# A change to a kernel

A Trainium2 kernel in raw Bass for eight cores. Each change is traced through the code before it is run; then its result is given, and at the end why.

## The inputs

From the reference program:

~~~python
D_MODEL = 1024
BATCH = 8
SEQ = 2048
DEPTH = 4
FOX_HEAD_DIM = 64
FOX_WIDTH = D_MODEL // 2
N_FOX_HEADS = FOX_WIDTH // FOX_HEAD_DIM
CONV_WIDTH = D_MODEL // 2
CONV_KERNEL = 3
N_MEM_HEADS = 4
MEM_HEAD_DIM = 128
MEM_WIDTH = N_MEM_HEADS * MEM_HEAD_DIM
MEM_TOKENS = 256
D_FF = -(-(8 * D_MODEL) // (3 * 256)) * 256
Q_BLOCK = 128
EPS = 1e-6
IN_SPLITS = (FOX_WIDTH, FOX_WIDTH, FOX_WIDTH, N_FOX_HEADS, CONV_WIDTH, CONV_WIDTH, CONV_WIDTH, D_MODEL, D_MODEL)
IN_WIDTH = sum(IN_SPLITS)
kernel_name = "fox_shortconv_gated_hybrid"
def setup_inputs(seed: int = 0) -> dict:
    key = jax.random.key(seed)
    ks = jax.random.split(key, 24)
    L, D = DEPTH, D_MODEL
    def w(k, shape, fan_in):
        return jax.random.normal(k, shape, jnp.float32) * (fan_in ** -0.5)
    def gain(k, shape):
        return 1.0 + 0.05 * jax.random.normal(k, shape, jnp.float32)
    return {
        "x": jax.random.normal(ks[0], (BATCH, SEQ, D), jnp.float32),
        "mem": jax.random.normal(ks[1], (BATCH, MEM_TOKENS, D), jnp.float32),
        "norm_mix": gain(ks[2], (L, D)),
        "w_in": w(ks[3], (L, D, IN_WIDTH), D),
        "b_f": 2.0 + 0.5 * jax.random.normal(ks[4], (L, N_FOX_HEADS), jnp.float32),
        "q_gain": gain(ks[5], (L, FOX_HEAD_DIM)),
        "k_gain": gain(ks[6], (L, FOX_HEAD_DIM)),
        "conv_w": w(ks[7], (L, CONV_KERNEL, CONV_WIDTH), CONV_KERNEL),
        "w_up_a": w(ks[8], (L, FOX_WIDTH, D), FOX_WIDTH),
        "w_up_b": w(ks[9], (L, CONV_WIDTH, D), CONV_WIDTH),
        "w_o": w(ks[10], (L, D, D), 2 * D),
        "norm_mem_q": gain(ks[11], (L, D)),
        "norm_mem_kv": gain(ks[12], (L, D)),
        "w_cq": w(ks[13], (L, D, MEM_WIDTH), D),
        "w_ckv": w(ks[14], (L, D, 2 * MEM_WIDTH), D),
        "cq_gain": gain(ks[15], (L, MEM_HEAD_DIM)),
        "ck_gain": gain(ks[16], (L, MEM_HEAD_DIM)),
        "w_co": w(ks[17], (L, MEM_WIDTH, D), MEM_WIDTH),
        "norm_ffn": gain(ks[18], (L, D)),
        "w_gu": w(ks[19], (L, D, 2 * D_FF), D),
        "w_down": w(ks[20], (L, D_FF, D), D_FF),
    }
~~~

## The kernel

This version passes the check below. Parts that the changes do not touch are left out, as marked.

~~~python
import numpy as np
import ml_dtypes
from contextlib import ExitStack
import concourse.bass as bass
import concourse.mybir as mybir
from concourse.bass_utils import run_bass_kernel_spmd
F32 = mybir.dt.float32
BF16 = mybir.dt.bfloat16
AF = mybir.ActivationFunctionType
ALU = mybir.AluOpType
D = 1024
T = 2048
DEPTH = 4
NB = 8
MEMT = 256
DFF = 2816
NCH = DFF // 128
EPS = 1e-6
NEG = -30000.0
ENGS = ("pe", "act", "dve", "pool", "sp")
class Res:
    __slots__ = ("w", "r", "tw", "tr", "live")
    def __init__(self):
        self.w = None
        self.r = {}
        self.tw = 0.0
        self.tr = 0.0
        self.live = None
class Op:
    __slots__ = ("eng", "fn", "deps", "signal", "dma_sem", "val", "clock")
    def __init__(self, eng, fn, dma_sem):
        self.eng = eng
        self.fn = fn
        self.deps = []
        self.signal = False
        self.dma_sem = dma_sem
        self.val = None
        self.clock = None
    def key(self):
        return self.dma_sem if self.dma_sem is not None else self.eng
class Sched:
    def __init__(self):
        self.all = []
        self.dma_keys = []
        self.last_dma = {}
        self.dma_eng = {}
# ... lines 47 to 77 left out
    def emit(self, nc, es, final_waits=()):
# ... lines 79 to 111 left out
        for e in ENGS:
            sems[e] = es.enter_context(nc.semaphore("sem_" + e))
        for k in self.dma_keys:
            sems[k] = es.enter_context(nc.semaphore("dsem_" + k))
# ... lines 116 to 123 left out
        block = es.enter_context(nc.Block())
        engobj = {"pe": "tensor", "act": "scalar", "dve": "vector", "pool": "gpsimd", "sp": "sync"}
        def make(e):
            def body(eng):
                for o, picked in plan[e]:
# ... lines 129 to 133 left out
                    elif o.signal:
                        ins.then_inc(sems[e], 1)
                if e == "sp":
                    for d in final_waits:
                        eng.wait_ge(sems[d.key()], real[id(d)])
            return body
        for e in ENGS:
            getattr(block, engobj[e])(make(e))
class Tile:
    __slots__ = ("ap", "lo", "hi", "rs", "name")
    def __init__(self, ap, lo, hi, name):
        self.ap = ap
        self.lo = lo
        self.hi = hi
        self.rs = lo + hi
        self.name = name
class Pool:
    def __init__(self, items):
        self.free = list(items)
    def get(self):
        best = min(self.free, key=lambda t: max(max(r.tw, r.tr) for r in t.rs))
        self.free.remove(best)
        return best
    def put(self, t):
        self.free.append(t)
    def t_avail(self):
        return min(max(max(r.tw, r.tr) for r in t.rs) for t in self.free)
class U:
    __slots__ = ("eng", "ev", "rd", "take", "space")
    def __init__(self, eng, ev=(), rd=(), take=(), space=()):
        self.eng = eng
        self.ev = ev
        self.rd = rd
        self.take = take
        self.space = space
class Thread:
    __slots__ = ("gen", "prio", "u", "name", "group", "slack")
    def __init__(self, gen, prio, name, group, slack):
        self.group = group
        self.slack = slack
        self.gen = gen
        self.prio = prio
        self.name = name
        self.u = None
def flat(xs):
    out = []
    for x in xs:
        if isinstance(x, Res):
            out.append(x)
        elif isinstance(x, Tile):
            out.extend(x.rs)
        else:
            out.extend(flat(x))
    return out
def _host_consts():
    cb = np.zeros((128, 14 * 128), np.float32)
    cb[:, 0:128] = np.eye(128)
    s = np.arange(128)[:, None]
    t = np.arange(128)[None, :]
    cb[:, 128:256] = np.where(s <= t, 0.0, NEG)
    cb[:64, 256:320] = 1.0 / 64
    cb[64:, 320:384] = 1.0 / 64
    cb[:, 384:512] = 1.0 / 128
    cb[:, 512:640] = 1.0 / 1024
    cb[:, 640:768] = 1.0
    for h in range(8):
        base = 64 if h % 2 == 0 else 0
        q0 = 768 + (h // 2) * 128 + base
        k0 = 768 + (4 + h // 2) * 128 + base
        for j, r in enumerate((h, 32 + h, 64 + h)):
            cb[r, q0 + j] = -1.0
            cb[r, k0 + 3 + j] = 1.0
        for j in range(3):
            cb[96, q0 + 3 + j] = 1.0
            cb[96, k0 + j] = 1.0
    return cb.astype(ml_dtypes.bfloat16)
PV_GMIX, PV_GMQ, PV_GMKV, PV_GFFN = 0, 32, 64, 96
PV_QG, PV_KG, PV_CQG, PV_CKG = 128, 132, 136, 140
PV_CONV = 144
PV_BF = 192
PV_N = 196
def _host_pvec(inp):
    pv = np.zeros((128, PV_N), np.float32)
    p = np.arange(128)
    for l in range(DEPTH):
        for k in range(8):
            pv[:, PV_GMIX + l * 8 + k] = inp["norm_mix"][l, k * 128 + p]
            pv[:, PV_GMQ + l * 8 + k] = inp["norm_mem_q"][l, k * 128 + p]
            pv[:, PV_GMKV + l * 8 + k] = inp["norm_mem_kv"][l, k * 128 + p]
            pv[:, PV_GFFN + l * 8 + k] = inp["norm_ffn"][l, k * 128 + p]
        pv[:, PV_QG + l] = inp["q_gain"][l, p % 64]
        pv[:, PV_KG + l] = inp["k_gain"][l, p % 64]
        pv[:, PV_CQG + l] = inp["cq_gain"][l, p]
        pv[:, PV_CKG + l] = inp["ck_gain"][l, p]
        for i in range(3):
            for c in range(4):
                pv[:, PV_CONV + (l * 3 + i) * 4 + c] = inp["conv_w"][l, i, c * 128 + p]
        for base in (0, 32, 64):
            pv[base:base + 8, PV_BF + l] = inp["b_f"][l]
    return pv
P_Q, P_K, P_V, P_Z, P_GB, P_GC, P_GA, P_GBM = 0, 4, 8, 12, 16, 20, 24, 32
P_UP, P_WO, P_CQ, P_CK, P_CV, P_CO = 40, 48, 56, 60, 64, 68
P_G, P_U, P_DN = 72, 94, 116
P_N = 140
PARTS = ((0, 7), (7, 7), (14, 8))
def _host_weights(inp):
    wp = np.zeros((DEPTH, P_N, 128, 8, 128), np.float32)
    wf = np.zeros((DEPTH, 128, 8, 96), np.float32)
    def put(l, p, w, k0=0):
        k = w.shape[0] // 128
        n = w.shape[1] // 128
        wp[l, p:p + n, :, k0:k0 + k, :] = w.reshape(k, 128, n, 128).transpose(2, 1, 0, 3)
    for l in range(DEPTH):
        wi = inp["w_in"][l]
        put(l, P_Q, wi[:, 0:512])
        put(l, P_K, wi[:, 512:1024])
        put(l, P_V, wi[:, 1024:1536])
        put(l, P_Z, wi[:, 1544:2056])
        put(l, P_GB, wi[:, 2056:2568])
        put(l, P_GC, wi[:, 2568:3080])
        put(l, P_GA, wi[:, 3080:4104])
        put(l, P_GBM, wi[:, 4104:5128])
        put(l, P_UP, inp["w_up_a"][l])
        put(l, P_UP, inp["w_up_b"][l], 4)
        put(l, P_WO, inp["w_o"][l])
        put(l, P_CQ, inp["w_cq"][l])
        put(l, P_CK, inp["w_ckv"][l])
        co = inp["w_co"][l].reshape(4, 128, 4, 2, 128)
        wp[l, P_CO:P_CO + 4] = co.transpose(2, 1, 3, 0, 4).reshape(4, 128, 8, 128)
        put(l, P_G, inp["w_gu"][l][:, :DFF])
        put(l, P_U, inp["w_gu"][l][:, DFF:])
        for i, (c0, n) in enumerate(PARTS):
            put(l, P_DN + 8 * i, inp["w_down"][l][c0 * 128:(c0 + n) * 128])
        fw = wi[:, 1536:1544].reshape(8, 128, 8).transpose(1, 0, 2)
        for base in (0, 32, 64):
            wf[l, :, :, base:base + 8] = fw
    return wp.reshape(DEPTH, P_N, 128, 1024), wf.reshape(DEPTH, 128, 768)
B_KV = 0
NKV = 8
KVB = 3584
B_MG = 0
B_CO = 16384
B_QM = 24576
B_Q = 28672
NQ = 3
B_AO = B_Q + NQ * 2048
B_XT = B_AO + 8192
B_KM = B_XT + 4096
B_VM = B_KM + 2048
B_AT = B_VM + 2048
NAT = 16
B_WS = B_AT + NAT * 1024
NWS = 6
B_WF = B_WS + NWS * 2048
NWF = 4
RB_BYTES = B_WF + NWF * 2048
GR = 512
FFN_US = 226.0
MIX_US = (290.0, 345.0)
PACE = 0.85
NS = 2.0
KV_AT = (2, 3, 4, 5)
def build(nl=DEPTH):
    nc = bass.Bass("TRN2", target_bir_lowering=False)
    x_d = nc.dram_tensor("x", [128, 4, 8, 512], F32, kind="ExternalInput").ap()
    mem_d = nc.dram_tensor("mem", [128, 4, 512], F32, kind="ExternalInput").ap()
    cbf_d = nc.dram_tensor("cbf", [128, 14 * 128], BF16, kind="ExternalInput").ap()
    pv_d = nc.dram_tensor("pvec", [128, PV_N], F32, kind="ExternalInput").ap()
    wp_d = nc.dram_tensor("wp", [DEPTH, P_N, 128, 1024], F32, kind="ExternalInput").ap()
    wf_d = nc.dram_tensor("wf", [DEPTH, 128, 768], F32, kind="ExternalInput").ap()
    out_d = nc.dram_tensor("out", [128, 4, 8, 512], F32, kind="ExternalOutput").ap()
    mn_d = nc.dram_tensor("memn", [128, 4, 512], F32).ap()
    kv_d = nc.dram_tensor("kvs", [4, 2, 128, KVB // 2], BF16).ap()
    es = ExitStack()
    with es:
        def sb(name, shape, dt):
            return es.enter_context(nc.sbuf_tensor(name, shape, dt))
        hT = sb("hT", [128, 4, 8, 512], F32)
        uT = sb("uT", [128, 4, 8, 512], BF16)
        RB = sb("RB", [128, RB_BYTES // 2], BF16)
        cbf = sb("cbf_s", [128, 14 * 128], BF16)
        pv = sb("pv_s", [128, PV_N], F32)
        pv2 = sb("pv2_s", [128, 16], F32)
        wfr = sb("wfr", [128, 8, 96], BF16)
        sm_t = sb("small", [128, 16], F32)
        cc_t = sb("ccar", [128, 8], F32)
        sq_t = [sb(f"sq{i}", [128, 512], BF16) for i in range(3)]
        f32_t = [sb(f"f32_{i}", [128, 514], F32) for i in range(6)]
        pt_t = [sb(f"pt{i}", [128, 512], BF16) for i in range(4)]
        ps_t = [es.enter_context(nc.psum_tensor(f"ps{i}", [128, 512], F32)) for i in range(8)]
        S = Sched()
        clk = {e: 0.0 for e in ENGS}
        def one(t, name):
            return Tile(t, [Res()], [Res()], name)
        banks = Pool([Tile(t, [Res()], [], f"ps{i}") for i, t in enumerate(ps_t)])
        sqp = Pool([one(t, f"sq{i}") for i, t in enumerate(sq_t)])
        f32p = Pool([one(t, f"f32_{i}") for i, t in enumerate(f32_t)])
        ptp = Pool([one(t, f"pt{i}") for i, t in enumerate(pt_t)])
        grl = [Res() for _ in range(RB_BYTES // GR)]
        grh = [Res() for _ in range(RB_BYTES // GR)]
        H = [[one(hT[:, tb, k, :], f"h{k}_{tb}") for tb in range(4)] for k in range(8)]
        UT = [[one(uT[:, tb, k, :], f"u{k}_{tb}") for tb in range(4)] for k in range(8)]
        r_const, r_pv2, r_wfr, r_carry, r_mn = Res(), Res(), Res(), Res(), [Res() for _ in range(4)]
        r_cc = [Res() for _ in range(4)]
        r_kvd = [[Res() for _ in range(2)] for _ in range(4)]
        IDENT = cbf[:, 0:128]
        MASKB = cbf[:, 128:256]
        BD64 = cbf[:, 256:384]
        ONES128 = cbf[:, 384:512]
        ONESD = cbf[:, 512:640]
        ONE1 = cbf[:, 640:768]
        EPSC = pv2[:, 12:13]
        def pcol(c):
            return pv[:, c:c + 1]
        fired = set()
        threads = []
        def fire(*name):
            fired.add(name)
        cur = [None]
        spent = {}
        def spawn(gen, prio, name="", group=None, slack=0.06):
            was = cur[0]
            th = Thread(gen, prio, name, group if group is not None else was.group if was else None, slack)
            step(th)
            cur[0] = was
        def step(th):
            cur[0] = th
            try:
                th.u = next(th.gen)
                if th not in threads:
                    threads.append(th)
            except StopIteration:
                if th in threads:
                    threads.remove(th)
        def prio(th):
# ... lines 369 to 374 left out
            return 0.5 if done < PACE * lead else th.prio
        def room(off, n):
            return all(r.live is None for r in grl[off // GR:(off + n) // GR])
        def start_of(u):
            t = clk["pe"] if u.eng == "pe" else 0.0
            for x in flat(u.rd() if callable(u.rd) else u.rd):
                t = max(t, x.tw)
            for p, n in u.take:
                t = max(t, p.t_avail())
            return t
        def may(u):
# ... lines 386 to 388 left out
            for p, n in u.take:
                if len(p.free) < n:
                    return False
            for off, n in u.space:
                if not room(off, n):
                    return False
            return True
        def run():
            while threads:
# ... lines 398 to 413 left out
                step(pick)
        def tile(off, nbytes, name, shape=None, dt=None):
            g = slice(off // GR, (off + nbytes + GR - 1) // GR)
            t = Tile(None, grl[g], grh[g], name)
            for r in t.rs:
                assert r.live is None, (name, r.live)
                r.live = name
            ap = RB[:, off // 2:(off + nbytes) // 2]
            t.ap = ap
            return t
        def drop(t):
            for r in t.rs:
                assert r.live == t.name, (t.name, r.live)
                r.live = None
# ... lines 428 to 442 left out
        LAT = {"pe": 0.25, "act": 0.1, "dve": 0.1, "pool": 0.1, "sp": 0.1}
        def A(eng, meth, reads, writes, n=512, **kw):
            rs, ws = flat(reads), flat(writes)
            t = clk[eng]
            for r in rs:
                t = max(t, r.tw)
            for w in ws:
                t = max(t, w.tw if eng != "pe" else 0.0, w.tr)
            o = S.op(eng, (meth, kw), reads=rs, writes=ws)
            end = t + span_of(eng, meth, n, kw)
            if eng == "pe" and cur[0] is not None and cur[0].group is not None:
                g = cur[0].group
                spent[g] = spent.get(g, 0.0) + span_of(eng, meth, n, kw)
            clk[eng] = end
            for r in rs:
                r.tr = max(r.tr, end)
            for w in ws:
                w.tw = end + LAT[eng]
                w.tr = 0.0
            return o
        def DMA(eng, key, reads, writes, mb=0.5, **kw):
            rs, ws = flat(reads), flat(writes)
            t = clk[eng]
            for r in rs:
                t = max(t, r.tw)
            for w in ws:
                t = max(t, w.tw, w.tr)
            o = S.op(eng, ("dma_start", kw), reads=rs, writes=ws, dma_sem=key)
            clk[eng] = t + 0.9
            clk["dma"] = max(clk.get("dma", 0.0), t) + mb * 5.0
            for r in rs:
                r.tr = max(r.tr, clk["dma"] + 2.0)
            for w in ws:
                w.tw = clk["dma"] + 2.0
                w.tr = 0.0
            return o
        def mm(bank, out, lhsT, rhs, start, stop, reads, n=512):
            A("pe", "matmul", reads, [bank], n=n, out=out, lhsT=lhsT, rhs=rhs, start=start, stop=stop)
        def proj(bank, w, wap, acts, nk):
            for k in range(nk):
                mm(bank, bank.ap[:, :], wap(k), acts[k].ap, k == 0, k == nk - 1, [w, acts[k]])
        def ln_exp(src, reads, dst, scale, bias=None, p=slice(0, 128), n=512):
            kw = {} if bias is None else {"bias": bias}
            rd = reads if bias is None else list(reads) + [r_pv2]
            A("act", "activation", rd, [dst], n=n, out=dst.ap[p, 0:n], in_=src, func=AF.Ln, **({"scale": 1.0} if bias is not None else {}), **kw)
            A("act", "activation", [dst], [dst], n=n, out=dst.ap[p, 0:n], in_=dst.ap[p, 0:n], func=AF.Exp, scale=scale)
        slots = {}
        def load(key, p, off, nb=2048):
            t = tile(off, nb, f"w{key}_{p}")
            DMA("pool", f"w{off}", [], [t], mb=0.4 * nb / 2048, out=t.ap, in_=wp_d[key[0], p][:, 0:nb // 2])
            t.ap = t.ap.rearrange("p (k c) -> p k c", c=128)
            slots[key, p] = t
            fire("w", key, p)
        def W(key, p):
            t = slots[key, p]
            return t, (lambda k: t.ap[:, k, :])
        def unload(key, p):
            drop(slots.pop((key, p)))
        def ring(seq, base, n):
            for i, (key, p, nb) in enumerate(seq):
                off = base + (i % n) * 2048
                yield U("pool", space=[(off, 2048)])
                load(key, p, off, nb)
# ... lines 506 to 518 left out
        def ffn_pieces():
            out = []
            for part, (c0, n) in enumerate(PARTS):
                out += [("gu", part, c) for c in range(c0 + (1 if part else 0), c0 + n)]
                if part < 2:
                    out.append(("gu", part + 1, PARTS[part + 1][0]))
                out += [("dn", part, m) for m in range(8)]
            return out
        def ffn_panels(key):
            seq = []
            for what, part, i in ffn_pieces():
                if what == "gu":
                    seq += [(key, P_G + i, 2048), (key, P_U + i, 2048)]
                else:
                    seq.append((key, P_DN + 8 * part + i, PARTS[part][1] * 256))
            return seq
        def norm_T(l, tb, gbase, ev, name):
            bank = None
            for k in range(8):
# ... lines 538 to 542 left out
                yield U("pe", rd=[sq])
                mm(bank, bank.ap[:, :], ONESD, sq.ap[:, :], k == 0, k == 7, [sq, r_const])
                sqp.put(sq)
            yield U("act", rd=[bank], take=[(f32p, 1)])
            rstd = f32p.get()
            ln_exp(bank.ap[:, :], [bank], rstd, -0.5, bias=EPSC)
            banks.put(bank)
            for k in range(8):
                yield U("dve", rd=[rstd])
                t = UT[k][tb]
                A("dve", "scalar_tensor_tensor", [H[k][tb], rstd, r_const], [t],
                  out=t.ap, in0=H[k][tb].ap, scalar=pcol(gbase + k), in1=rstd.ap[:, 0:512], op0=ALU.mult, op1=ALU.mult)
            f32p.put(rstd)
            fire(name, l, tb)
        def sigmoid(bank, t):
            A("act", "activation", [bank], [t], out=t.ap[:, 0:512], in_=bank.ap[:, :], func=AF.Exp, scale=-1.0)
            A("act", "activation", [t, r_pv2], [t], out=t.ap[:, 0:512], in_=t.ap[:, 0:512], func=AF.Ln, bias=pv2[:, 13:14], scale=1.0)
            A("act", "activation", [t], [t], out=t.ap[:, 0:512], in_=t.ap[:, 0:512], func=AF.Exp, scale=-1.0)
        def resid(bank, m, tb):
            A("dve", "tensor_tensor", [bank, H[m][tb]], [H[m][tb]], out=H[m][tb].ap, in0=bank.ap[:, :], in1=H[m][tb].ap, op=ALU.add)
            banks.put(bank)
        class Blocks:
            def __init__(self):
                self.held = set()
            @property
            def free(self):
                return [b for b in range(NKV) if b not in self.held and room(B_KV + b * KVB, KVB)]
            def when(self, b):
                g = slice((B_KV + b * KVB) // GR, (B_KV + (b + 1) * KVB) // GR)
                return max(max(r.tw, r.tr) for r in grl[g] + grh[g])
            def get(self):
                b = min(self.free, key=self.when)
                self.held.add(b)
                return b
            def t_avail(self):
                return min(self.when(b) for b in self.free)
        kvb = Blocks()
        ct = {}
        kt, qt, vt, ao, co, mg = {}, {}, {}, {}, {}, {}
        nq = [0]
        def f_path(key, tb, first):
            l = key[0]
            u = [UT[k][tb] for k in range(8)]
            if first:
                yield U("pool", space=[(B_XT, 2048)])
                if key[1] == 0:
                    DMA("pool", "wf", [], [r_wfr], mb=0.3, out=wfr[:, :, :], in_=wf_d[l])
                for b in range(2):
                    ct[b] = tile(B_XT + b * 1024, 1024, f"ct{key}_{b}")
                    A("dve", "memset", [], [ct[b].hi], ap=ct[b].ap[64:128, :], constant=1.0)
            yield U("pe", ev=[("u1", l, tb)] + ([] if first else [("ct", l, tb - 1)]), rd=u + [r_wfr], take=[(banks, 1), (f32p, 2)])
            fb, t, cf = banks.get(), f32p.get(), f32p.get()
            for k in range(8):
                mm(fb, fb.ap[0:96, :], wfr[:, k, :], u[k].ap, k == 0, k == 7, [r_wfr, u[k]])
            A("act", "activation", [fb, r_pv2], [t], out=t.ap[0:96, 0:512], in_=fb.ap[0:96, :], func=AF.Exp, bias=pv2[0:96, 8 + l:9 + l], scale=-1.0)
            A("act", "activation", [t, r_pv2], [t], out=t.ap[0:96, 0:512], in_=t.ap[0:96, 0:512], func=AF.Ln, bias=pv2[0:96, 13:14], scale=1.0)
            banks.put(fb)
            init = 0.0 if tb == 0 else sm_t[0:96, tb - 1:tb]
            c = ct[tb % 2]
            A("dve", "tensor_tensor_scan", [t, r_carry], [cf], out=cf.ap[0:96, 0:512], data0=t.ap[0:96, 0:512], data1=t.ap[0:96, 0:512],
              initial=init, op0=ALU.add, op1=ALU.max)
            A("dve", "tensor_copy", [cf], [r_carry], n=1, out=sm_t[0:96, tb:tb + 1], in_=cf.ap[0:96, 511:512])
            for p in (96, 64, 32):
                A("dve", "tensor_copy", [cf], [c], n=260, out=c.ap[0:p, :], in_=cf.ap[0:p, 0:512])
                if p > 32:
                    A("dve", "tensor_tensor", [cf, c], [cf], out=cf.ap[0:p, 0:512], in0=cf.ap[0:p, 0:512], in1=c.ap[0:p, :], op=ALU.subtract)
            f32p.put(t)
            f32p.put(cf)
            fire("ct", l, tb)
        def block(key, pr, tb):
            b = kvb.get()
            off = B_KV + b * KVB
            kt[key, pr, tb] = [tile(off + hh * 1024, 1024, f"k{key}_{pr}_{hh}_{tb}") for hh in range(2)]
            vt[key, pr, tb] = tile(off + 2048, 1536, f"v{key}_{pr}_{tb}")
            kvb.held.discard(b)
            return RB[:, off // 2:(off + KVB) // 2]
        def qkv(key, pr, tb):
            l = key[0]
            wk, wka = W(key, P_K + pr)
            wq, wqa = W(key, P_Q + pr)
            wv, wva = W(key, P_V + pr)
            u = [UT[k][tb] for k in range(8)]
            qs = nq[0] % NQ
            nq[0] += 1
            st = {}
            def part_a(which, w, wa, sq):
                pb = banks.get()
                proj(pb, w, wa, u, 8)
                A("act", "activation", [pb], [sq], out=sq.ap[:, :], in_=pb.ap[:, :], func=AF.Square)
                st[which] = (pb, sq)
            def part_b(which, gcol, tiles):
                pb, sq = st[which]
                msb, rstd = banks.get(), f32p.get()
                mm(msb, msb.ap[:, :], BD64, sq.ap[:, :], True, True, [sq, r_const])
                ln_exp(msb.ap[:, :], [msb], rstd, -0.5, bias=EPSC)
                for hh, t in enumerate(tiles):
                    p = slice(64 * hh, 64 * hh + 64)
                    A("dve", "scalar_tensor_tensor", [pb, rstd, r_const, r_pv2], [t.hi if hh else t.lo],
                      out=t.ap[p, :], in0=pb.ap[p, :], scalar=gcol[p, :], in1=rstd.ap[p, 0:512], op0=ALU.mult, op1=ALU.mult)
                for x in (pb, msb):
                    banks.put(x)
                sqp.put(sq)
                f32p.put(rstd)
            def aug(base, tiles):
                ab = banks.get()
                sel = cbf[:, base + pr * 128: base + (pr + 1) * 128]
                mm(ab, ab.ap[:, :], sel, ct[tb % 2].ap, True, True, [ct[tb % 2], r_const])
                for hh, t in enumerate(tiles):
                    p = slice(0, 64) if hh else slice(64, 128)
                    A("dve", "tensor_copy", [ab], [t.lo if hh else t.hi], out=t.ap[p, :], in_=ab.ap[p, :])
                banks.put(ab)
            yield U("pe", ev=[("u1", l, tb)], rd=u + [wk], take=[(banks, 1), (sqp, 2)])
            sqs = sqp.get(), sqp.get()
            part_a("k", wk, wka, sqs[0])
            yield U("pe", rd=[wq], take=[(banks, 1)])
            part_a("q", wq, wqa, sqs[1])
            yield U("pe", rd=[st["k"][1]], take=[(banks, 1), (f32p, 1), (kvb, 1)])
            whole = block(key, pr, tb)
            part_b("k", pcol(PV_KG + l), kt[key, pr, tb])
            qoff = B_Q + qs * 2048
            yield U("pe", rd=[st["q"][1]], take=[(banks, 1), (f32p, 1)], space=[(qoff, 2048)])
            qt[key, pr, tb] = [tile(qoff + hh * 1024, 1024, f"q{key}_{pr}_{hh}_{tb}") for hh in range(2)]
            part_b("q", pv2[:, l:l + 1], qt[key, pr, tb])
            yield U("pe", rd=[wv], take=[(banks, 1)])
            v = vt[key, pr, tb]
            v3 = v.ap.rearrange("p (i c) -> p i c", c=192)
            vb = banks.get()
            for ii in range(4):
                for k in range(8):
                    mm(vb, vb.ap[:, ii * 128:(ii + 1) * 128], u[k].ap[:, ii * 128:(ii + 1) * 128], wva(k), k == 0, k == 7, [wv, u[k]], n=128)
            vb3 = vb.ap[:, :].rearrange("p (a b) -> p a b", b=128)
            A("pool", "memset", [], [v], n=130, ap=v3[:, :, 64:128], constant=1.0)
            A("dve", "tensor_copy", [vb], [v], n=256, out=v3[:, :, 0:64], in_=vb3[:, :, 0:64])
            A("dve", "tensor_copy", [vb], [v], n=256, out=v3[:, :, 128:192], in_=vb3[:, :, 64:128])
            banks.put(vb)
            yield U("pe", ev=[("ct", l, tb)], rd=[ct[tb % 2]], take=[(banks, 1)])
            aug(768, qt[key, pr, tb])
            yield U("pe", rd=[ct[tb % 2]], take=[(banks, 1)])
            aug(1280, kt[key, pr, tb])
            fire("qkv", key, pr, tb)
            if tb < 2:
                DMA("sp", f"ks{pr}{tb}", kt[key, pr, tb] + [v], [r_kvd[pr][tb]], mb=0.4, out=kv_d[pr, tb], in_=whole)
        def qkv_all(key, after):
            l, hf = key
            for pr in range(4):
                if hf:
                    for tb in range(2):
                        yield U("sp", ev=after, take=[(kvb, 1)])
                        whole = block(key, pr, tb)
                        DMA("sp", f"kr{pr}{tb}", [r_kvd[pr][tb]], kt[key, pr, tb] + [vt[key, pr, tb]], mb=0.4, out=whole, in_=kv_d[pr, tb])
                        fire("qkv", key, pr, tb)
                for tb in (2 * hf, 2 * hf + 1):
                    yield U("pe", ev=after + [("w", key, P_K + pr), ("w", key, P_Q + pr), ("w", key, P_V + pr)])
                    yield from qkv(key, pr, tb)
                for p in (P_K, P_Q, P_V):
                    unload(key, p + pr)
            for b in range(2):
                drop(ct[b])
            fire("qkv", key)
        def att_s(key, queue):
            l, hf = key
            for pr in range(4):
                for j in (2 * hf, 2 * hf + 1):
                    for hh in range(2):
                        for i in range(4 * j + 4):
                            yield U("pe", ev=[("qkv", key, pr, j), ("qkv", key, pr, i // 4)], rd=lambda: [kt[key, pr, i // 4][hh], qt[key, pr, j][hh]], take=[(banks, 1), (ptp, 1)])
                            k_, q_ = kt[key, pr, i // 4][hh], qt[key, pr, j][hh]
                            r = i - 4 * j
                            c0 = 128 * max(r, 0)
                            n = 512 - c0
                            sbk, pt = banks.get(), ptp.get()
                            ii = (i % 4) * 128
                            mm(sbk, sbk.ap[:, 0:n], k_.ap[:, ii:ii + 128], q_.ap[:, c0:512], True, r < 0, [k_, q_], n=n)
                            if r >= 0:
                                mm(sbk, sbk.ap[:, 0:128], IDENT, MASKB, False, True, [r_const], n=128)
                            A("act", "activation", [sbk], [pt], n=n, out=pt.ap[:, 0:n], in_=sbk.ap[:, 0:n], func=AF.Exp)
                            banks.put(sbk)
                            queue.append((pr, j, hh, i, c0, n, pt))
                            fire("s", key, pr, j, hh, i)
                        drop(qt[key, pr, j][hh])
                for tb in range(2 * hf + 2):
                    for t in kt[key, pr, tb]:
                        drop(t)
        def att_pv(key, queue):
            l, hf = key
            for pr in range(4):
                for j in (2 * hf, 2 * hf + 1):
                    for hh in range(2):
                        ob = None
                        last = 4 * j + 3
                        vlo = 64 * hh
                        for i in range(last + 1):
                            ev = [("s", key, pr, j, hh, i)]
                            yield U("pe", ev=ev, rd=lambda: [queue[0][6]], take=[(banks, 1)] if ob is None else [])
                            _, _, _, _, c0, n, pt = queue.pop(0)
                            if ob is None:
                                ob = banks.get()
                            v = vt[key, pr, i // 4]
                            va = v.ap.rearrange("p (i c) -> p i c", c=192)[:, i % 4, vlo:vlo + 128]
                            mm(ob, ob.ap[:, c0:512], va, pt.ap[:, 0:n], i == 0, i == last, [pt, v], n=n)
                            ptp.put(pt)
                        spawn(att_fin(key, pr, j, hh, ob), 0, "fin")
                for tb in range(2 * hf + 2):
                    drop(vt[key, pr, tb])
            fire("att", key)
        def att_fin(key, pr, j, hh, ob):
            olo, dlo = (64, 0) if hh else (0, 64)
            off = B_AO + pr * 2048 + (j % 2) * 1024
            yield U("act", rd=[ob], take=[(f32p, 1)], space=[] if hh else [(off, 1024)])
            rec = f32p.get()
            ln_exp(ob.ap[dlo:dlo + 64, :], [ob], rec, -1.0, p=slice(dlo, dlo + 64))
            if hh == 0:
                ao[key, pr, j] = tile(off, 1024, f"ao{key}_{pr}_{j}")
            t = ao[key, pr, j]
            A("dve", "tensor_tensor", [ob, rec], [t.hi if hh else t.lo], out=t.ap[olo:olo + 64, :], in0=ob.ap[olo:olo + 64, :],
              in1=rec.ap[dlo:dlo + 64, 0:512], op=ALU.mult)
            banks.put(ob)
            f32p.put(rec)
            if hh:
                fire("ao", key, pr, j)
        def conv(key):
            l, hf = key
            for c in range(4):
                wev = [("w", key, p + c) for p in (P_GC, P_Z, P_GB)]
                w0, w1, w2 = (pcol(PV_CONV + (l * 3 + i) * 4 + c) for i in range(3))
                for tb in (2 * hf, 2 * hf + 1):
# ... lines 769 to 776 left out
                    if tb == 0:
                        A("dve", "memset", [], [x], n=2, ap=x.ap[:, 0:2], constant=0.0)
                    else:
                        A("dve", "tensor_copy", [r_cc[c]], [x], n=2, out=x.ap[:, 0:2], in_=cc_t[:, 2 * c:2 * c + 2])
# ... lines 781 to 944 left out
            def __init__(self, n):
                self.free = list(range(n))
            def get(self):
                return self.free.pop(0)
            def put(self, x):
                self.free.append(x)
            def t_avail(self):
                return 0.0
# ... lines 953 to 999 left out
        def mem_half(key):
            l, hf = key
            tbs = (2 * hf, 2 * hf + 1)
            yield U("pe", ev=[("wo", key), ("u2", l, tbs[0])], space=[(B_AO, 8192), (B_QM, 4096)])
            om = {tb: [tile(B_AO + (tb % 2) * 4096 + h * 1024, 1024, f"om{key}_{tb}_{h}") for h in range(4)] for tb in tbs}
            for h in range(4):
                for tb in tbs:
                    yield U("pe", ev=[("u2", l, tb), ("w", key, P_CQ + h)])
                    spawn(mem_att(key, tb, h, om[tb]), 2.5, "ma")
            for m in range(8):
                for tb in tbs:
                    yield U("pe", ev=[("om", l, tb, h) for h in range(4)] + [("w", key, P_CO + m // 2)], rd=lambda: om[tb] + [slots[key, P_CO + m // 2]], take=[(banks, 1)])
                    w, wa = W(key, P_CO + m // 2)
                    b = banks.get()
                    proj(b, w, lambda k: wa((m % 2) * 4 + k), om[tb], 4)
                    resid(b, m, tb)
                if m % 2:
                    unload(key, P_CO + m // 2)
            for tb in tbs:
                for t in om[tb]:
                    drop(t)
                fire("h2", l, tb)
            if hf:
                for t in kv["k"] + kv["v"]:
                    drop(t)
            kvb.held -= {6, 7}
            fire("mem", key)
        class Places:
            def __init__(self):
                self.held = set()
            @property
            def free(self):
                return [i for i in range(NAT) if i not in self.held]
            def get(self):
                i = min(self.free, key=lambda i: max(grl[(B_AT + i * 1024) // GR].tr, grl[(B_AT + i * 1024) // GR].tw))
                self.held.add(i)
                return i
            def t_avail(self):
                return min(grl[(B_AT + i * 1024) // GR].tr for i in self.free)
        ats = Places()
        ffs = Slots(2)
        def ffn(key):
            l, hf = key
            tbs = (2 * hf, 2 * hf + 1)
            at = {}
            def gu(c, tb):
                u = [UT[k][tb] for k in range(8)]
                yield U("pe", ev=[("u3", l, tb), ("w", key, P_G + c), ("w", key, P_U + c)], rd=lambda: u + [slots[key, P_G + c], slots[key, P_U + c]],
                        take=[(banks, 1), (f32p, 1), (ats, 1), (ffs, 1)])
                g, sg, place, tok = banks.get(), f32p.get(), ats.get(), ffs.get()
                w, wa = W(key, P_G + c)
                proj(g, w, wa, u, 8)
                sigmoid(g, sg)
                A("dve", "tensor_tensor", [g, sg], [sg], out=sg.ap[:, 0:512], in0=g.ap[:, :], in1=sg.ap[:, 0:512], op=ALU.mult)
                banks.put(g)
                yield U("pe", take=[(banks, 1)])
                b = banks.get()
                w, wa = W(key, P_U + c)
                proj(b, w, wa, u, 8)
                t = tile(B_AT + place * 1024, 1024, f"at{key}_{c}_{tb}")
                at[c, tb] = t, place
                A("dve", "tensor_tensor", [b, sg], [t], out=t.ap, in0=b.ap[:, :], in1=sg.ap[:, 0:512], op=ALU.mult)
                banks.put(b)
                f32p.put(sg)
                ffs.put(tok)
            for what, part, i in ffn_pieces():
                c0, ncp = PARTS[part]
                if what == "gu":
                    for tb in tbs:
                        yield from gu(i, tb)
                    unload(key, P_G + i)
                    unload(key, P_U + i)
                    continue
                p = P_DN + 8 * part + i
                for tb in tbs:
                    xs = [at[c, tb][0] for c in range(c0, c0 + ncp)]
                    yield U("pe", ev=[("w", key, p)], rd=lambda: xs + [slots[key, p]], take=[(banks, 1)])
                    b = banks.get()
                    w, wa = W(key, p)
                    proj(b, w, wa, xs, ncp)
                    resid(b, i, tb)
                unload(key, p)
                if part == 2 and l == nl - 1:
                    for tb in tbs:
                        spawn(store(tb, i), -1, "st")
                if i == 7:
                    for c in range(c0, c0 + ncp):
                        for tb in tbs:
                            t, place = at.pop((c, tb))
                            drop(t)
                            ats.held.discard(place)
            for tb in tbs:
                fire("h3", l, tb)
        stores = {}
        def store(tb, m):
            yield U("sp", rd=[H[m][tb]])
            stores[m] = (DMA("sp", f"o{m}", [H[m][tb]], [], mb=0.25, out=out_d[:, tb, m, :], in_=hT[:, tb, m, :]))
        def mixer(key, before):
            l, hf = key
# ... lines 1099 to 1104 left out
            def fp():
                yield U("pe", ev=after + [("qkv", before)] if before else [])
                for i, tb in enumerate(tbs):
                    yield from f_path(key, tb, i == 0)
            spawn(fp(), 2.5, "f")
# ... lines 1110 to 1115 left out
                spawn(mem_kv(l), 5, "kv")
            spawn(merge(key), 7, "merge")
            spawn(w_o(key), 4, "wo")
            for tb in tbs:
                spawn(norm_T(l, tb, PV_GMQ + l * 8, [("h1", l, tb)], "u2"), -0.6 + 0.1 * tb, "n2", slack=NS)
                spawn(norm_T(l, tb, PV_GFFN + l * 8, [("h2", l, tb)], "u3"), -0.6 + 0.1 * tb, "n3", slack=NS)
            spawn(mem_half(key), 3, "mem")
            spawn(ffn(key), 8, "ffn", group=("ffn", key))
        DMA("act", "cc", [], [r_const], mb=0.2, out=cbf[:, :], in_=cbf_d[:, :])
        DMA("act", "cp", [], [r_pv2], mb=0.05, out=pv[:, :], in_=pv_d[:, :])
        for k in range(0, 8, 2):
            DMA("sp", f"x0_{k}", [], [H[k][0], H[k + 1][0]], mb=0.25, out=hT[:, 0, k:k + 2, :], in_=x_d[:, 0, k:k + 2, :])
        for tb in range(1, 4):
            DMA("sp", f"x{tb}", [], [H[k][tb] for k in range(8)], mb=1.0, out=hT[:, tb, :, :], in_=x_d[:, tb, :, :])
        for tb in range(4):
            fire("h3", -1, tb)
        A("dve", "tensor_scalar", [r_pv2], [r_pv2], n=4, out=pv2[:, 0:4], in0=pv[:, PV_QG:PV_QG + 4], scalar1=0.125, scalar2=None, op0=ALU.mult)
        A("dve", "tensor_scalar", [r_pv2], [r_pv2], n=4, out=pv2[:, 4:8], in0=pv[:, PV_CQG:PV_CQG + 4], scalar1=float(128 ** -0.5), scalar2=None, op0=ALU.mult)
        A("dve", "tensor_scalar", [r_pv2], [r_pv2], n=4, out=pv2[:, 8:12], in0=pv[:, PV_BF:PV_BF + 4], scalar1=-1.0, scalar2=None, op0=ALU.mult)
        A("dve", "memset", [], [r_pv2], n=1, ap=pv2[:, 12:13], constant=EPS)
        A("dve", "memset", [r_const], [r_pv2, r_const], n=1, ap=pv2[:, 13:14], constant=1.0)
        keys = [(l, hf) for l in range(nl) for hf in range(2)]
        spawn(ring([x for key in keys for x in mix_panels(key)], B_WS, NWS), -1, "ring")
        spawn(ring([x for key in keys for x in ffn_panels(key)], B_WF, NWF), -1, "fring")
        spawn(mem_norm(), 5, "mn")
        for i, key in enumerate(keys):
            spawn(mixer(key, keys[i - 1] if i else None), -2, "mixer", group=("mix", key))
        run()
        build.clock = dict(clk)
        S.emit(nc, es, final_waits=[stores[m] for m in range(8)])
    return nc
def make_in_maps(inputs):
    cbf = _host_consts()
    pvec = _host_pvec(inputs)
    wp, wf = _host_weights(inputs)
    x = np.asarray(inputs["x"], dtype=np.float32)
    mem = np.asarray(inputs["mem"], dtype=np.float32)
    maps = []
    for b in range(x.shape[0]):
        xt = x[b].reshape(4, 512, 8, 128).transpose(3, 0, 2, 1)
        mt = mem[b].reshape(MEMT, 8, 128).transpose(2, 1, 0).reshape(128, 4, 512)
        maps.append({"x": np.ascontiguousarray(xt), "mem": np.ascontiguousarray(mt), "cbf": cbf, "pvec": pvec, "wp": wp, "wf": wf})
    return maps
def kernel(**inputs):
    inputs = {k: np.asarray(v) for k, v in inputs.items()}
    nc = build()
    maps = make_in_maps(inputs)
    res = run_bass_kernel_spmd(nc, maps, core_ids=list(range(NB)))
    out = [np.asarray(r["out"], dtype=np.float32).transpose(1, 3, 2, 0).reshape(T, D) for r in res.results]
    return np.stack(out, axis=0)
~~~

## The check

Each version is built for the chip and then run in the instruction-level simulator with its race detector on. The run must end, and the outputs must be finite and agree with the reference within bounds. A version can fail by a data race, a semaphore race, a deadlock, NaN or inf, wrong values, a read of memory that it has not written, or a refusal by the build. The simulator fills memory that was never written with NaN and refuses most reads of bytes that still belong to an earlier tile.

## Change 1, to the kernel above

~~~diff
--- before.py
+++ after.py
@@ -186,7 +186,7 @@
             out.extend(flat(x))
     return out
 def _host_consts():
-    cb = np.zeros((128, 14 * 128), np.float32)
+    cb = np.zeros((128, 6 * 128), np.float32)
     cb[:, 0:128] = np.eye(128)
     s = np.arange(128)[:, None]
     t = np.arange(128)[None, :]
@@ -196,16 +196,6 @@
     cb[:, 384:512] = 1.0 / 128
     cb[:, 512:640] = 1.0 / 1024
     cb[:, 640:768] = 1.0
-    for h in range(8):
-        base = 64 if h % 2 == 0 else 0
-        q0 = 768 + (h // 2) * 128 + base
-        k0 = 768 + (4 + h // 2) * 128 + base
-        for j, r in enumerate((h, 32 + h, 64 + h)):
-            cb[r, q0 + j] = -1.0
-            cb[r, k0 + 3 + j] = 1.0
-        for j in range(3):
-            cb[96, q0 + 3 + j] = 1.0
-            cb[96, k0 + j] = 1.0
     return cb.astype(ml_dtypes.bfloat16)
 PV_GMIX, PV_GMQ, PV_GMKV, PV_GFFN = 0, 32, 64, 96
 PV_QG, PV_KG, PV_CQG, PV_CKG = 128, 132, 136, 140
@@ -297,13 +287,15 @@
     nc = bass.Bass("TRN2", target_bir_lowering=False)
     x_d = nc.dram_tensor("x", [128, 4, 8, 512], F32, kind="ExternalInput").ap()
     mem_d = nc.dram_tensor("mem", [128, 4, 512], F32, kind="ExternalInput").ap()
-    cbf_d = nc.dram_tensor("cbf", [128, 14 * 128], BF16, kind="ExternalInput").ap()
+    cbf_d = nc.dram_tensor("cbf", [128, 6 * 128], BF16, kind="ExternalInput").ap()
     pv_d = nc.dram_tensor("pvec", [128, PV_N], F32, kind="ExternalInput").ap()
     wp_d = nc.dram_tensor("wp", [DEPTH, P_N, 128, 1024], F32, kind="ExternalInput").ap()
     wf_d = nc.dram_tensor("wf", [DEPTH, 128, 768], F32, kind="ExternalInput").ap()
     out_d = nc.dram_tensor("out", [128, 4, 8, 512], F32, kind="ExternalOutput").ap()
     mn_d = nc.dram_tensor("memn", [128, 4, 512], F32).ap()
     kv_d = nc.dram_tensor("kvs", [4, 2, 128, KVB // 2], BF16).ap()
+    one_d = nc.dram_tensor("ones", [8, 8, 3, 512], BF16, kind="ExternalInput").ap()
+    ag_d = nc.dram_tensor("aug", [4, 2, 8, 6, 512], BF16).ap()
     es = ExitStack()
     with es:
         def sb(name, shape, dt):
@@ -311,7 +303,7 @@
         hT = sb("hT", [128, 4, 8, 512], F32)
         uT = sb("uT", [128, 4, 8, 512], BF16)
         RB = sb("RB", [128, RB_BYTES // 2], BF16)
-        cbf = sb("cbf_s", [128, 14 * 128], BF16)
+        cbf = sb("cbf_s", [128, 6 * 128], BF16)
         pv = sb("pv_s", [128, PV_N], F32)
         pv2 = sb("pv2_s", [128, 16], F32)
         wfr = sb("wfr", [128, 8, 96], BF16)
@@ -334,6 +326,7 @@
         H = [[one(hT[:, tb, k, :], f"h{k}_{tb}") for tb in range(4)] for k in range(8)]
         UT = [[one(uT[:, tb, k, :], f"u{k}_{tb}") for tb in range(4)] for k in range(8)]
         r_const, r_pv2, r_wfr, r_carry, r_mn = Res(), Res(), Res(), Res(), [Res() for _ in range(4)]
+        r_ag = [[Res() for _ in range(2)] for _ in range(4)]
         r_cc = [Res() for _ in range(4)]
         r_kvd = [[Res() for _ in range(2)] for _ in range(4)]
         IDENT = cbf[:, 0:128]
@@ -584,12 +577,11 @@
             l = key[0]
             u = [UT[k][tb] for k in range(8)]
             if first:
-                yield U("pool", space=[(B_XT, 2048)])
+                yield U("pool", space=[(B_XT, 4096)])
                 if key[1] == 0:
                     DMA("pool", "wf", [], [r_wfr], mb=0.3, out=wfr[:, :, :], in_=wf_d[l])
                 for b in range(2):
-                    ct[b] = tile(B_XT + b * 1024, 1024, f"ct{key}_{b}")
-                    A("dve", "memset", [], [ct[b].hi], ap=ct[b].ap[64:128, :], constant=1.0)
+                    ct[b] = tile(B_XT + b * 2048, 2048, f"ct{key}_{b}")
             yield U("pe", ev=[("u1", l, tb)] + ([] if first else [("ct", l, tb - 1)]), rd=u + [r_wfr], take=[(banks, 1), (f32p, 2)])
             fb, t, cf = banks.get(), f32p.get(), f32p.get()
             for k in range(8):
@@ -603,11 +595,16 @@
               initial=init, op0=ALU.add, op1=ALU.max)
             A("dve", "tensor_copy", [cf], [r_carry], n=1, out=sm_t[0:96, tb:tb + 1], in_=cf.ap[0:96, 511:512])
             for p in (96, 64, 32):
-                A("dve", "tensor_copy", [cf], [c], n=260, out=c.ap[0:p, :], in_=cf.ap[0:p, 0:512])
+                A("dve", "tensor_copy", [cf], [c], n=260, out=c.ap[0:p, 0:512], in_=cf.ap[0:p, 0:512])
                 if p > 32:
-                    A("dve", "tensor_tensor", [cf, c], [cf], out=cf.ap[0:p, 0:512], in0=cf.ap[0:p, 0:512], in1=c.ap[0:p, :], op=ALU.subtract)
+                    A("dve", "tensor_tensor", [cf, c], [cf], out=cf.ap[0:p, 0:512], in0=cf.ap[0:p, 0:512], in1=c.ap[0:p, 0:512], op=ALU.subtract)
             f32p.put(t)
             f32p.put(cf)
+            A("dve", "tensor_scalar", [c], [c], n=130, out=c.ap[0:96, 512:1024], in0=c.ap[0:96, 0:512], scalar1=-1.0, scalar2=None, op0=ALU.mult)
+            for j in range(3):
+                for kq, lo in ((0, 0), (1, 512)):
+                    DMA("sp", f"aw{kq}{tb}", [c], [r_ag[tb][kq]], mb=0.02, out=ag_d[tb, kq, :, 3 * (1 - kq) + j, :], in_=c.ap[32 * j:32 * j + 8, lo:lo + 512])
+            drop(c)
             fire("ct", l, tb)
         def block(key, pr, tb):
             b = kvb.get()
@@ -615,7 +612,10 @@
             kt[key, pr, tb] = [tile(off + hh * 1024, 1024, f"k{key}_{pr}_{hh}_{tb}") for hh in range(2)]
             vt[key, pr, tb] = tile(off + 2048, 1536, f"v{key}_{pr}_{tb}")
             kvb.held.discard(b)
-            return RB[:, off // 2:(off + KVB) // 2]
+            return off
+        def kv_parts(off, pr, tb):
+            return ((RB[0:70, off // 2:off // 2 + 1024], kv_d[pr, tb][0:70, 0:1024]),
+                    (RB[:, off // 2 + 1024:(off + KVB) // 2], kv_d[pr, tb][:, 1024:KVB // 2]))
         def qkv(key, pr, tb):
             l = key[0]
             wk, wka = W(key, P_K + pr)
@@ -637,31 +637,28 @@
                 ln_exp(msb.ap[:, :], [msb], rstd, -0.5, bias=EPSC)
                 for hh, t in enumerate(tiles):
                     p = slice(64 * hh, 64 * hh + 64)
-                    A("dve", "scalar_tensor_tensor", [pb, rstd, r_const, r_pv2], [t.hi if hh else t.lo],
-                      out=t.ap[p, :], in0=pb.ap[p, :], scalar=gcol[p, :], in1=rstd.ap[p, 0:512], op0=ALU.mult, op1=ALU.mult)
+                    A("dve", "scalar_tensor_tensor", [pb, rstd, r_const, r_pv2], [t.lo],
+                      out=t.ap[0:64, :], in0=pb.ap[p, :], scalar=gcol[p, :], in1=rstd.ap[p, 0:512], op0=ALU.mult, op1=ALU.mult)
                 for x in (pb, msb):
                     banks.put(x)
                 sqp.put(sq)
                 f32p.put(rstd)
-            def aug(base, tiles):
-                ab = banks.get()
-                sel = cbf[:, base + pr * 128: base + (pr + 1) * 128]
-                mm(ab, ab.ap[:, :], sel, ct[tb % 2].ap, True, True, [ct[tb % 2], r_const])
-                for hh, t in enumerate(tiles):
-                    p = slice(0, 64) if hh else slice(64, 128)
-                    A("dve", "tensor_copy", [ab], [t.lo if hh else t.hi], out=t.ap[p, :], in_=ab.ap[p, :])
-                banks.put(ab)
+            def aug(kq, k, tiles, off):
+                to = RB[64:70, off // 2:off // 2 + 1024].rearrange("p (h n) -> p h n", n=512)
+                DMA("sp", k, [r_ag[tb][kq]], [t.hi for t in tiles], mb=0.03, out=to, in_=ag_d[tb, kq, 2 * pr:2 * pr + 2].rearrange("h r n -> r h n"))
             yield U("pe", ev=[("u1", l, tb)], rd=u + [wk], take=[(banks, 1), (sqp, 2)])
             sqs = sqp.get(), sqp.get()
             part_a("k", wk, wka, sqs[0])
             yield U("pe", rd=[wq], take=[(banks, 1)])
             part_a("q", wq, wqa, sqs[1])
-            yield U("pe", rd=[st["k"][1]], take=[(banks, 1), (f32p, 1), (kvb, 1)])
-            whole = block(key, pr, tb)
+            yield U("pe", ev=[("ct", l, tb)], rd=[st["k"][1]], take=[(banks, 1), (f32p, 1), (kvb, 1)])
+            off = block(key, pr, tb)
+            aug(0, f"ak{off}", kt[key, pr, tb], off)
             part_b("k", pcol(PV_KG + l), kt[key, pr, tb])
             qoff = B_Q + qs * 2048
             yield U("pe", rd=[st["q"][1]], take=[(banks, 1), (f32p, 1)], space=[(qoff, 2048)])
             qt[key, pr, tb] = [tile(qoff + hh * 1024, 1024, f"q{key}_{pr}_{hh}_{tb}") for hh in range(2)]
+            aug(1, f"aq{qs}", qt[key, pr, tb], qoff)
             part_b("q", pv2[:, l:l + 1], qt[key, pr, tb])
             yield U("pe", rd=[wv], take=[(banks, 1)])
             v = vt[key, pr, tb]
@@ -675,29 +672,25 @@
             A("dve", "tensor_copy", [vb], [v], n=256, out=v3[:, :, 0:64], in_=vb3[:, :, 0:64])
             A("dve", "tensor_copy", [vb], [v], n=256, out=v3[:, :, 128:192], in_=vb3[:, :, 64:128])
             banks.put(vb)
-            yield U("pe", ev=[("ct", l, tb)], rd=[ct[tb % 2]], take=[(banks, 1)])
-            aug(768, qt[key, pr, tb])
-            yield U("pe", rd=[ct[tb % 2]], take=[(banks, 1)])
-            aug(1280, kt[key, pr, tb])
             fire("qkv", key, pr, tb)
             if tb < 2:
-                DMA("sp", f"ks{pr}{tb}", kt[key, pr, tb] + [v], [r_kvd[pr][tb]], mb=0.4, out=kv_d[pr, tb], in_=whole)
+                for here, there in kv_parts(off, pr, tb):
+                    DMA("sp", f"ks{pr}{tb}", kt[key, pr, tb] + [v], [r_kvd[pr][tb]], mb=0.2, out=there, in_=here)
         def qkv_all(key, after):
             l, hf = key
             for pr in range(4):
                 if hf:
                     for tb in range(2):
                         yield U("sp", ev=after, take=[(kvb, 1)])
-                        whole = block(key, pr, tb)
-                        DMA("sp", f"kr{pr}{tb}", [r_kvd[pr][tb]], kt[key, pr, tb] + [vt[key, pr, tb]], mb=0.4, out=whole, in_=kv_d[pr, tb])
+                        off = block(key, pr, tb)
+                        for here, there in kv_parts(off, pr, tb):
+                            DMA("sp", f"kr{pr}{tb}", [r_kvd[pr][tb]], kt[key, pr, tb] + [vt[key, pr, tb]], mb=0.2, out=here, in_=there)
                         fire("qkv", key, pr, tb)
                 for tb in (2 * hf, 2 * hf + 1):
                     yield U("pe", ev=after + [("w", key, P_K + pr), ("w", key, P_Q + pr), ("w", key, P_V + pr)])
                     yield from qkv(key, pr, tb)
                 for p in (P_K, P_Q, P_V):
                     unload(key, p + pr)
-            for b in range(2):
-                drop(ct[b])
             fire("qkv", key)
         def att_s(key, queue):
             l, hf = key
@@ -712,7 +705,7 @@
                             n = 512 - c0
                             sbk, pt = banks.get(), ptp.get()
                             ii = (i % 4) * 128
-                            mm(sbk, sbk.ap[:, 0:n], k_.ap[:, ii:ii + 128], q_.ap[:, c0:512], True, r < 0, [k_, q_], n=n)
+                            mm(sbk, sbk.ap[:, 0:n], k_.ap[0:70, ii:ii + 128], q_.ap[0:70, c0:512], True, r < 0, [k_, q_], n=n)
                             if r >= 0:
                                 mm(sbk, sbk.ap[:, 0:128], IDENT, MASKB, False, True, [r_const], n=128)
                             A("act", "activation", [sbk], [pt], n=n, out=pt.ap[:, 0:n], in_=sbk.ap[:, 0:n], func=AF.Exp)
@@ -1122,6 +1115,9 @@
             spawn(mem_half(key), 3, "mem")
             spawn(ffn(key), 8, "ffn", group=("ffn", key))
         DMA("act", "cc", [], [r_const], mb=0.2, out=cbf[:, :], in_=cbf_d[:, :])
+        for tb in range(4):
+            for kq in range(2):
+                DMA("sp", "ao", [], [r_ag[tb][kq]], mb=0.01, out=ag_d[tb, kq][:, 3 * kq:3 * kq + 3, :], in_=one_d[2 * tb + kq])
         DMA("act", "cp", [], [r_pv2], mb=0.05, out=pv[:, :], in_=pv_d[:, :])
         for k in range(0, 8, 2):
             DMA("sp", f"x0_{k}", [], [H[k][0], H[k + 1][0]], mb=0.25, out=hT[:, 0, k:k + 2, :], in_=x_d[:, 0, k:k + 2, :])
@@ -1147,6 +1143,7 @@
 def make_in_maps(inputs):
     cbf = _host_consts()
     pvec = _host_pvec(inputs)
+    ones = np.ones((8, 8, 3, 512), ml_dtypes.bfloat16)
     wp, wf = _host_weights(inputs)
     x = np.asarray(inputs["x"], dtype=np.float32)
     mem = np.asarray(inputs["mem"], dtype=np.float32)
@@ -1154,7 +1151,7 @@
     for b in range(x.shape[0]):
         xt = x[b].reshape(4, 512, 8, 128).transpose(3, 0, 2, 1)
         mt = mem[b].reshape(MEMT, 8, 128).transpose(2, 1, 0).reshape(128, 4, 512)
-        maps.append({"x": np.ascontiguousarray(xt), "mem": np.ascontiguousarray(mt), "cbf": cbf, "pvec": pvec, "wp": wp, "wf": wf})
+        maps.append({"x": np.ascontiguousarray(xt), "mem": np.ascontiguousarray(mt), "cbf": cbf, "ones": ones, "pvec": pvec, "wp": wp, "wf": wf})
     return maps
 def kernel(**inputs):
     inputs = {k: np.asarray(v) for k, v in inputs.items()}
~~~

### Trace

1. Hunks in order.
 - `_host_consts`, `cbf_d`, `cbf`: 14*128 columns become 6*128; the selector matrices go.
 - New DRAM: `one_d` [8,8,3,512] input, `ag_d` [4,2,8,6,512] scratch, tracked by `r_ag[tb][kq]`.
 - `f_path`: space at `B_XT` 2048 to 4096, each `ct` tile 2048 bytes, memset of ones gone, a negated copy at columns 512:1024, six DMAs to `ag_d` on keys `aw{kq}{tb}`, then `drop(c)`.
 - `block` returns `off`; `kv_parts` splits the spill into K rows 0:70 and V.
 - `part_b` writes both heads to partitions 0:64; `aug` is now a DMA into partitions 64:70.
 - `qkv` waits for `ct` at its third yield; the two matmul aug stages go.
 - Spill and refill are two DMAs per key; the `drop(ct[b])` loop goes.
 - `att_s`: score matmul over 70 rows.
 - Start: eight DMAs on key `ao`; the host supplies `ones`.

2. Does any printed line still use `cbf` past column 767? The slices left are `IDENT` 0:128 through `ONE1` 640:768. The old users, bases 768 and 1280, are both inside the removed `aug`. Closed.

3. Are all bytes of `ag_d` written before `aug` reads them? `ao` writes rows `3*kq:3*kq+3`: rows 0..2 for kq 0, rows 3..5 for kq 1. `aw` writes row `3 * (1 - kq) + j`: 3,4,5 for kq 0 and 0,1,2 for kq 1. All six rows, all eight heads. The `ao` source is `one_d[2 * tb + kq]`, index 0..7, shape [8,3,512], equal to its destination. `make_in_maps` supplies "ones". Complete.

4. Are the signs and heads right? Formerly q held -c in rows 0..2 and ones in 3..5; k held ones in 0..2 and +c in 3..5. Now kq 0 goes to k (`aug(0, ...kt`) with `lo` 0, +c in rows 3..5; kq 1 goes to q with `lo` 512, -c in rows 0..2. The dot product is again -c_q + c_k over three bf16 pieces. Source `c.ap[32 * j:32 * j + 8` holds heads 0..7, and `2 * pr:2 * pr + 2` picks head 2pr+hh for tile hh. The piece order over j does not affect the sum as both sides pair pieces with ones. Negation in bf16 is exact. Values agree.

5. Does the score matmul read unwritten partitions? Partitions 0:64 come from `out=t.ap[0:64, :]` and 64:70 from `RB[64:70, ...]`, whose 1024 elements are exactly the two head tiles. The matmul reads `[0:70]` of both operands. Partitions 70..127 are no longer read there; the mask matmul uses `IDENT` and `MASKB` over 128 rows, both full. The accumulation still begins with `start` True. Closed.

6. Is `part_b` legal for hh=1? Inputs `pb`, `gcol` and `rstd` start at partition 64; output starts at 0. Each operand carries its own start partition, and 64 partitions fit from either. The SBUF inputs `rstd` and the scalar share quadrant 2; `pb` is in PSUM, the only PSUM tensor input. The Trainium skill's VectorE hang needs two SBUF tensor inputs in different quadrants, absent here. Tracking moves with it: `[t.lo]` is named for both heads, while the DMA names `t.hi`, so bytes and resources agree.

7. The spill. `kv_parts` K part: partitions 0:70, columns 0:1024. V part: columns 1024:1792, all 128 partitions. For `tb < 2`, rows 70..127 of the K columns in `kv_d` are never written, nor read, as refill uses the same pairs. Both `ks` DMAs write `r_kvd[pr][tb]` and both `kr` DMAs write all of `kt` and `vt`. A reader then waits for the last one, by which time both have landed. Sharing a key is safe here.

8. The `aw` key: three DMAs per (kq, tb), all writing `r_ag[tb][kq]`. `aug` reads `r_ag` and waits for the third. Next layer's `aw` must wait for the `aug` readers of four pairs; these carry keys `ak{off}` and `aq{qs}`. If a reader table keeps one entry per key, reuse of one offset is ordered through `t.hi`, so the latest reader stands for the earlier. Fine.

9. The `ao` key: eight DMAs on one semaphore, each with a different `r_ag`. Can a wait for 16 be met by mixed increments? The Trainium skill on DMA engines warns that two DMAs in flight on one semaphore can fill each other's count. The resources alone would not order these eight. `Sched` keeps `self.last_dma` and `self.dma_eng` beside `dma_keys`, names that fit a dependency of each DMA on the previous one with its key, yet `op` is in lines 47 to 77, left out. The four stores on each `o{m}` in the earlier version also name no written resource, so they show the same pattern, though there only the final total is waited on. This stays the one open place; no printed line shows the race.

10. `ct` lifetime. `drop(c)` follows the `aw` DMAs that name `c` as read, so a later tile on those granules waits for them through the resources. Only tracing-time ownership is freed. The old `drop(ct[b])` is gone, so nothing is dropped twice. `B_XT` to `B_KM` is 4096 bytes; two tiles of 2048 fill it exactly. `room` waits if another owner is there; the memory-side code is left out.

11. Can tracing deadlock on the earlier `ct` wait? `qkv` now waits holding two banks and two of three `sq` slots, where formerly it waited holding a K block, Q tile and weights. `f_path` needs one bank of eight and two of six `f32p`, no `sq`, `u1` that `qkv` already passed, and the previous block's `ct`. It does not depend on this `qkv`; the next key's depends on `("qkv", before)`. Other bank holders release without it as far as printed. At run time each dependency points to an earlier traced operation and queues follow trace order, including the SP queue where `aw` precedes `aug`. No cycle found.

12. Other reads of `c`: the first copies fill `c.ap[0:96, 0:512]` before the negation reads them, and the DMAs read rows up to 72. Semaphore growth is 8+8+3+1 = 20 keys. SBUF use shrinks.

13. Weighing: shapes, values, written bytes and tile tracking all close. The riskiest new access is the `aug` DMA into partitions 64:70 of reused tiles, closed by `[r_ag[tb][kq]], [t.hi for t in tiles]` together with the matmul naming whole tiles. What remains is the shared `ao` semaphore, resting on unseen chaining that `last_dma` suggests. The forecast is a pass, with a semaphore race as the main alternative.

Verdict before the run: it passes the check (chance of passing: 80 in 100).

### Result

The version failed with a semaphore race.

~~~text
SemaphoreRace: SP (I-48153) waits for semaphore $106 dsem_ao >= 16, which can be met by SP (I-48133) (incremented it to 16) and also by SP (I-48140) (incremented it to 128): on hardware the wait may pass after either.
~~~

## Trying a fix

Step 9 found this: `dsem_ao` reaches 16 with I-48133 and 128 with I-48140, the eighth DMA, while I-48153 waits for the first. Eight distinct `r_ag` entries give no order. A key per `kq` and `tb` gives each DMA its own count without serializing them.

~~~diff
--- before.py
+++ after.py
@@ -1118,5 +1118,5 @@
         for tb in range(4):
             for kq in range(2):
-                DMA("sp", "ao", [], [r_ag[tb][kq]], mb=0.01, out=ag_d[tb, kq][:, 3 * kq:3 * kq + 3, :], in_=one_d[2 * tb + kq])
+                DMA("sp", f"ao{kq}{tb}", [], [r_ag[tb][kq]], mb=0.01, out=ag_d[tb, kq][:, 3 * kq:3 * kq + 3, :], in_=one_d[2 * tb + kq])
         DMA("act", "cp", [], [r_pv2], mb=0.05, out=pv[:, :], in_=pv_d[:, :])
         for k in range(0, 8, 2):
~~~

Each `ao` semaphore now receives one increment of 16, so a wait for 16 has one source. The repeated `ak` and `aq` keys have resource dependencies between their uses, and the `aw`, `ks` and `kr` repeats write shared resources. Seven semaphores are added and no memory. The remaining risk is a fault hidden by this one, perhaps in a left-out line that shares memory with the K tiles. A pass is the more likely outcome. Chance of passing: 83 in 100.

The patched version passed the check.

The run confirms that the reported semaphore race is gone and that no second fault showed in this check; it did not run the patched version on a chip. The patch cures the fault: a wait on any of the eight `ao` keys now has one DMA to count. The transfers may still overlap and all of change 1 stays. It gives up seven more semaphores, making 27 new keys. The printed code shows no other place to mend.

## Why change 1 failed

The rule comes from the message and the Trainium skill's page on DMA engines: with two transfers in flight on one semaphore, later increments can fill an earlier count. If the slices are carried as printed, the outer dimension is 8, so k is at most 8 and the sequencer adds 8 or more at once per transfer. Two issues could then reach 16 with no data landed.

Before the change no such count existed: the ones came from the `memset` into `ct`, ordered through the tile, and `aug` was a matmul on it. The next writer of each `r_ag` entry after `ao` is `aw`, which waits for that entry's `ao` count. `aw` writes other rows.

The trace in hindsight. Step 9 asked the right question and admitted that "The resources alone would not order these eight", then leaned on `last_dma`, among "names that fit a dependency of each DMA on the previous one with its key". A name was taken as an ordering; the message shows that the left-out lines do not order I-48140 after I-48133.

The printed calls gave that reading no support. `x0_{k}`, `ks{pr}{tb}` and `kr{pr}{tb}` give separate keys to transfers on separate resources, while the repeated keys `wf` and `w{off}` are chained through a shared resource or tile. `ao` is the only new key whose repeats share none and whose intermediate counts are waited for. The patched version follows the same pattern as `x0_{k}`. Step 9 also did not compute k from the outer dimension of 8.

Step 13 then forecast a pass with the strongest open fault unresolved. `ks`, `kr` and `aw` repeats do share written resources. The 20 keys of step 12 recount correctly for change 1.

To carry over. When several DMAs share one semaphore key and an operation waits for an intermediate count, check that each DMA which the wait does not count is ordered after that wait or after the DMAs that it counts, through a shared resource or another dependency. Otherwise the count does not show that the DMA it is meant for has landed; separate keys or a wait for the final total cure that.
